# A change to a kernel

A Trainium2 kernel in raw Bass. Each change is traced through the code before it is run; then its result is given, and at the end why.

## The inputs

From the reference program:

~~~python
D_MODEL = 1024
BATCH = 1
SEQ = 512
DEPTH = 2
GRID_W = 64
CTX_LEN = 256
D_MIX = D_MODEL
MLSTM_HEADS = 4
MLSTM_WIDTH = D_MIX // 2
MLSTM_HD = MLSTM_WIDTH // MLSTM_HEADS
MLSTM_CHUNK = 64
SHORT_CONV = 3
N_GATES = 4 * MLSTM_HEADS
FOURIER_HEADS = 4
FOURIER_WIDTH = D_MIX // 4
FOURIER_HD = FOURIER_WIDTH // FOURIER_HEADS
CONV_WIDTH = D_MIX - MLSTM_WIDTH - FOURIER_WIDTH
CONV_K = 31
D_FF = 4 * D_MODEL
Q_OFF = 0
K_OFF = MLSTM_WIDTH
V_OFF = 2 * MLSTM_WIDTH
O_OFF = 3 * MLSTM_WIDTH
G_OFF = 4 * MLSTM_WIDTH
MLSTM_COLS = 4 * MLSTM_WIDTH + N_GATES
F_OFF = MLSTM_COLS
C_OFF = F_OFF + FOURIER_WIDTH
P_IN = C_OFF + 2 * CONV_WIDTH
EPS = 1e-6
POS_BASE = 10000.0
DEPTH_2 = 1
HEAD_DIM = 64
NSA_HEADS = 8
NSA_KV_HEADS = 2
NSA_GROUP = NSA_HEADS // NSA_KV_HEADS
NSA_WIDTH = NSA_HEADS * HEAD_DIM
KV_WIDTH = NSA_KV_HEADS * HEAD_DIM
N_BRANCH = 3
CMP_LEN = 32
CMP_STRIDE = 16
SEL_BLOCK = 64
SEL_TOPK = 16
WINDOW = 512
FORCE_SCORE = 1e4
POOL_WINDOWS = (2, 4, 8, 16)
def setup_inputs(seed=0):
    out = dict(first_inputs(seed))
    for name, value in second_inputs(seed + 1).items():
        if name != "x":
            out[name + "_2"] = value
    return out
def setup_inputs(seed=0):
    import zlib
    import numpy as np
    out = dict(_drawn_inputs(seed))
    spreads = {}
    factors = {'b_conv_ln': 2.997, 'cmp_pos_k_2': 2.774}
    for name, (base, spread) in spreads.items():
        noise = np.random.default_rng([zlib.crc32(name.encode()), seed]).standard_normal(out[name].shape)
        drawn = base * np.exp(spread * noise) if base else spread * noise
        out[name] = __import__('jax').numpy.asarray(drawn.astype(out[name].dtype))
    for name, factor in factors.items():
        out[name] = (out[name] * factor).astype(out[name].dtype)
    return out
~~~

## The kernel

This version passes the check below. Parts that the changes do not touch are left out, as marked.

~~~python
from contextlib import ExitStack
import numpy as np
import concourse.bass as bass
from concourse import mybir
F32 = mybir.dt.float32
F32R = mybir.dt.float32r
I32 = mybir.dt.int32
ALU = mybir.AluOpType
ACT = mybir.ActivationFunctionType
AXX = mybir.AxisListType.X
P = 128
D = 1024
KC = D // P
TX, TC = 512, 256
T = TX + TC
# ... lines 16 to 25 left out
UNITS = [("nsa", c, g, tb) for c in range(4) for tb in range(4) for g in range(2)]
UNITS += [("mem", c, g, tb) for c in range(2) for tb in range(4) for g in range(2)]
# ... lines 28 to 37 left out
def column_offsets():
    at, n = {}, 0
    for layer in range(LAYERS):
        for name, k in LAYER_COLS:
            at[name, layer] = n
            n += k
    for name, k in LAST_COLS:
        at[name] = n
        n += k
    return at, n
COL, NCOL = column_offsets()
# ... lines 49 to 70 left out
CONSTS = [("ident", P), ("ones", P), ("ones64", P), ("rope_turn", P), ("dft_chan", 256), ("hide_t_lt_s", P),
          ("hide_t_gt_s", P), ("hide_s_gt_t", P), ("cmp_hide", 128), ("head_rows", 512), ("rope_freq", 1),
          ("eps", 1), ("pool_inv", 2), ("pool_first", 32), ("cond_pick", 2)]
def const_offsets():
    at, n = {}, 0
    for name, k in CONSTS:
        at[name] = (n, k)
        n += k
    return at, n
CONST, NCONST = const_offsets()
# ... lines 81 to 86 left out
    def up(self, signal=None):
        signal = signal or self.step
        signal.made += 1
        self.last = (signal.sem, signal.made)
        return signal.sem, 1
    def own(self):
        return self.last
    def next(self, signal, n=1):
        self.seen[signal] = self.seen.get(signal, 0) + n
        return signal.sem, self.seen[signal]
def pt_layout():
    at, n = {}, 0
    for d in range(2):
        for s in range(6):
            for group in ((0, 1, 2, 3), (4, 5)):
                for tb in group:
# ... lines 103 to 108 left out
                    if seen:
                        at[d, s, tb] = n
                        n += P
    return at, n
# ... lines 113 to 127 left out
def build(nc, a):
    with ExitStack() as ctx:
# ... lines 130 to 141 left out
        with nc.sbuf_tensor("X", [P, KC, T], F32) as X, nc.sbuf_tensor("H", [P, KC * T], F32) as H, \
                nc.sbuf_tensor("R", [P, 21528], F32) as R, nc.sbuf_tensor("ring", [P, SLOTS * SLOT], F32) as ring, \
                nc.sbuf_tensor("tmp", [P, 2 * T], F32) as tmp, nc.sbuf_tensor("sq", [P, T], F32) as sq, \
                nc.sbuf_tensor("adarow", [P, 2, P], F32) as adarow, \
                nc.sbuf_tensor("spare", [P, T], F32) as spare:
            pass
        rounded = [("X", 0, KC * T), ("H", 0, KC * T), ("R", 0, KC * T), ("R", KC * T, 24 + KC * T),
                   ("R", 24 + 2 * KC * T, KC * T), ("R", 24 + 3 * KC * T, 4 * T), ("ring", 0, SLOT),
                   ("ring", SLOT, 2 * SLOT), ("tmp", 0, 2 * T), ("sq", 0, T), ("adarow", 0, 2 * P),
                   ("spare", 0, T)]
        rounded = {(name, at): sb(f"{name}_rounded_{at}", [P, n], F32R) for name, at, n in rounded}
        psum = ctx.enter_context(nc.psum_tensor("psum", [P, 8, 512], F32))
        def part(buf, at, *shape):
            n = int(np.prod(shape))
            v = buf[:, at:at + n]
# ... lines 157 to 163 left out
        def rounded_part(name, at, *shape):
            first = max(a for n, a in rounded if n == name and a <= at)
            return part(rounded[name, first], at - first, *shape)
# ... lines 167 to 191 left out
        MLP_LO = [part(R, 18456 + k * T, T) for k in range(4)] + [part(tmp, k * T, T) for k in range(2)]
        MLP_LO += [sq[:, :], spare[:, :]]
        MLP_LO_R = [rounded_part("R", 18456 + k * T, T) for k in range(4)]
        MLP_LO_R += [rounded_part("tmp", k * T, T) for k in range(2)]
# ... lines 196 to 198 left out
        GR = part(tmp, 0, 2, T)
# ... lines 200 to 216 left out
        CMP, CMPT = part(H, 4096, 2, 4, 4, 32), part(H, 5120, 8, P)
# ... lines 218 to 220 left out
        def const(name):
            at, n = CONST[name]
            return con[:, at:at + n]
        def col(name, i=0, layer=None, n=1):
            at = COL[name if layer is None else (name, layer)] + i
            return cols[:, at:at + n]
        ident, ones, ones64, rope_turn = (const(n) for n in ("ident", "ones", "ones64", "rope_turn"))
        eps = const("eps")
        pe_step, dve_step, act_step = signal("pe_step"), signal("dve_step"), signal("act_step")
        pe_tile_for = {"dve": signal("pe_tile_for_dve"), "act": signal("pe_tile_for_act")}
        dve_bank_free, act_bank_free = signal("dve_bank_free"), signal("act_bank_free")
        bank_free = {"dve": dve_bank_free, "act": act_bank_free}
        dve_ready_pe, act_ready_pe = signal("dve_ready_for_pe"), signal("act_ready_for_pe")
        dve_ready_act, act_ready_dve = signal("dve_ready_for_act"), signal("act_ready_for_dve")
# ... lines 235 to 241 left out
        dve_cmp_probs = signal("dve_compressed_probabilities_ready")
# ... lines 243 to 259 left out
        bank_turn = [(b, None, 0) for b in range(6)]
# ... lines 261 to 266 left out
        def keys_seen(u):
            kind, _, _, tb = UNITS[u]
            return (TC, 1) if kind == "mem" else ((tb + 1) * P, 2)
        heads = [(Q2[:, c, :], TX, "g_q_nsa_2", slice(0, TX)) for c in range(4)]
        heads += [(KS, TX, "g_k_slc_2", slice(0, TX))]
        heads += [(MK[:, c, :], TC, "g_k_mem_2", None) for c in range(2)]
        heads += [(KW, TX, "g_k_win_2", slice(0, TX))]
        heads += [(KCMP, NCMP, "g_k_cmp_2", slice(31, TX, 16))]
        heads += [(QM[:, c, :], TX, "g_q_mem_2", None) for c in range(2)]
        step_after = ["k_raw", "v_raw", "ks", "vs", "mem", "kw", "vw", "zn", "k_cmp", "zm0", "zm1"]
# ... lines 277 to 281 left out
        def _(pe):
# ... lines 283 to 301 left out
            def tile(reader, turn=bank_turn):
                n, who, count = turn.pop(0)
                if who:
                    pe.wait_ge(bank_free[who].sem, count)
                tiles[reader].append(n)
                frees[reader] += 1
                turn.append((n, reader, frees[reader]))
                return psum[:, n]
# ... lines 310 to 385 left out
            def layer_program(layer):
# ... lines 387 to 395 left out
                def up(k):
                    return H_HI_R[:, k, :]
# ... lines 398 to 404 left out
                for m in (2, 0, 3, 1):
                    project_split(win("conv", m), streams, up, low, "act" if m >= 2 else "dve",
                                  dve_ready_pe if m == 2 else None)
# ... lines 408 to 424 left out
                pe.wait_ge(*w.next(dve_ready_pe))
                b = tile("dve")
                for i in range(6):
                    for d in range(2):
                        for e in range(2):
                            o = ((e * 6 + i) * 2 + d) * 4
                            mm = pe.matmul(b[:, o:o + 4], ROWS[0:4, 2 * d + e, i * P:i * P + P], ident[0:4, 0:4],
                                           start=True, stop=True)
                mm.then_inc(*w.up(pe_tile_for["dve"]))
                pe.wait_ge(*w.next(dve_ready_pe))
# ... lines 435 to 449 left out
                pe.wait_ge(*w.next(dve_ready_pe))
# ... lines 451 to 457 left out
                banks = [tile("dve") for _ in range(2)]
                for i in range(4):
                    wt = raw(a["dft_x"][:, i * UNIT:(i + 1) * UNIT])
                    for c in range(2):
                        for cs in range(2):
                            mm = pe.matmul(banks[c][:, 0:TX], FA[:, i, c, cs, :], wt[:, cs * TX:(cs + 1) * TX],
# ... lines 464 to 477 left out
                for hd in range(HEADS):
# ... lines 479 to 498 left out
                    pe.wait_ge(*w.next(dve_ready_pe))
                    for d in range(2):
                        for g in ((0, 1, 2), (3, 4, 5)) if both else ((0, 1, 2), (3,)):
                            b = tile("dve")
                            for i, tb in enumerate(g):
                                keys = [s for s in (4, 5, 0, 1, 2, 3) if pt_at(d, s, tb) is not None]
                                for n, s in enumerate(keys):
                                    at = pt_at(d, s, tb)
                                    mm = pe.matmul(b[:, i * 129:i * 129 + 129], PT[:, at:at + P], V[:, s, hd, :],
# ... lines 508 to 511 left out
                for hd in range(HEADS):
                    pe.wait_ge(*w.next(dve_ready_pe))
                    for g in ((0, 1, 2, 3), (4, 5)) if both else ((0, 1, 2, 3),):
                        b = tile("dve")
                        for i, tb in enumerate(g):
                            mm = pe.transpose(b[:, i * P:i * P + P], HS[:, tb, hd, :], ident)
                        mm.then_inc(*w.up(pe_tile_for["dve"]))
                for m in range(KC):
                    project_split(a["w_out"][layer, :, m * P:m * P + P], streams, up, mixed_low, "dve",
                                  dve_ready_pe if m == 0 else None, order=[4, 5, 6, 7, 0, 1, 2, 3])
# ... lines 522 to 528 left out
                for q in range(QUARTERS):
                    for m in range(KC):
                        c0 = (q * KC + m) * P
                        project_split(a["w_mlp1"][layer, :, c0:c0 + P], streams, up,
                                      lambda k: MLP_LO_R[k], "act",
                                      dve_ready_pe if q == m == 0 else None)
                        if both:
                            ada_step()
                    for m in range(KC):
                        project_split(a["w_mlp2"][layer, q * D:(q + 1) * D, m * P:m * P + P], streams,
                                      lambda k: HID_HI_R[:, k, :], lambda k: HID_LO_R[:, k, :], "dve",
                                      dve_ready_pe if m == 0 else None)
                        if both and (q < QUARTERS - 1 or m == 0):
                            ada_step(more=q < QUARTERS - 1)
                        if q == QUARTERS - 1 and m >= 2:
                            norm_step(m - 2, streams, KC)
                    marks["hid_read", layer, q] = units[-1][1]
                marks["mlp", layer] = units[-1][1]
                norm_step(6, streams, KC)
                norm_step(7, streams, KC)
            def panel_raw(src, width):
                n = len(panels)
                panels.append([src, 0, width, None])
                pe.wait_ge(slot_loaded[n % SLOTS], 16 * (n // SLOTS + 1))
                return part(ring, n % SLOTS * SLOT, SLOT)
            pe.wait_ge(s_first, 48)
            pe.wait_ge(*w.next(act_ready_pe))
            for layer in range(LAYERS):
                layer_program(layer)
# ... lines 558 to 568 stand in the diff
                    z, n = heads[i - 2][0:2]
                    pe.matmul(tile("dve")[:, 0:n], rope_turn, z, start=True,
                              stop=True).then_inc(*w.up(pe_tile_for["dve"]))
            def after(what):
                if what in step_after:
                    head_step(step_after.index(what))
            chunks = [["q"] * 4, ["k_raw", "v_raw", "ks"], ["kw"], ["zn", "z", "z", "z"], ["vp", "vp", "zp", "zp"],
                      ["qm", "qm", "zm0", "zm1"]]
            for i, (c0, n) in enumerate(PANELS2):
                wt = panel(a["w_in_2"][0, :, c0:c0 + n], KC, n)
                for m, what in enumerate(chunks[i]):
                    project(wt, m, [X_COLS], h, list(range(KC)), "act", dve_ready_pe if i == m == 0 else None)
                    after(what)
                if i == 1:
                    by_token(wt, range(4), 384, 128, h, "act")
                    after("vs")
                if i == 2:
# ... lines 586 to 596 left out
                if i == 3:
                    for j, win in enumerate((KWIN, VWIN)):
                        pe.wait_ge(*w.next(dve_ready_pe))
# ... lines 600 to 610 left out
                    b = tile("act")
                    for tb in range(4):
                        mm = pe.matmul(b[32 * tb:32 * tb + NCMP, 0:P], HIDV, wt[:, 1, :], start=True, stop=True)
                    mm.then_inc(*w.up(pe_tile_for["act"]))
                    small_panel = len(panels) - 1
                    after("k_cmp")
                if i == 1:
                    pe.wait_ge(*w.next(dve_ready_pe, KC))
                    wt = panel(a["w_mem_kv_2"][0], KC, 512)
                    for m in range(2):
                        project(wt, m, [(0, TC)], lambda k: MEM[:, k, :], list(range(KC)), "act")
                    by_token(wt, range(2), 256, 256, lambda k: MEM[:, k, :], "act")
                    panel_done()
                    after("mem")
            wt = part(ring, small_panel % SLOTS * SLOT, 4, P)
            for c in range(2):
                pe.wait_ge(*w.next(dve_ready_pe))
# ... lines 628 to 635 stand in the diff
                    pe.wait_ge(bank_free[who].sem, count)
            turned_banks, result_banks = [(4, None, 0), (5, None, 0)], [(6, None, 0), (7, None, 0)]
            def scores(u):
                kind, c, g, tb = UNITS[u]
                lo, hi = 64 * g, 64 * g + 64
                n, _ = keys_seen(u)
                if kind == "mem":
                    q, keys = QM[lo:hi, c, tb * P:tb * P + P], [MK[lo:hi, c, :]]
                else:
                    q, keys = Q2[lo:hi, c, tb * P:tb * P + P], [KS[lo:hi, 0:n], KW[lo:hi, 0:n]]
                if u >= 2:
                    pe.wait_ge(*w.next(act_scores_read))
                first = 2 * (u % 2)
                tiles["dve"].append(first)
                for j, k in enumerate(keys):
                    mm = pe.matmul(psum[:, first + j, 0:n], q, k, start=True, stop=True)
                mm.then_inc(*w.up(pe_tile_for["dve"]))
            def turn(u):
                pe.wait_ge(*w.next(dve_ready_pe))
                n, branches = keys_seen(u)
                for j in range(branches):
                    b = tile("act", turn=turned_banks)
# ... lines 658 to 661 left out
            def values(u):
                pe.wait_ge(*w.next(act_ready_pe))
                kind, c, g, tb = UNITS[u]
# ... lines 665 to 667 left out
                else:
                    v = [(VCMP[:, tb, lo:hi], CMPT[:, 4 * g + c, :])]
                    v += [(VS[:, i, lo:hi], PROBT[:, u % 2, i, :]) for i in range(tb + 1)]
                    v += [(VW[:, i, lo:hi], PROBT[:, u % 2, 4 + i, :]) for i in range(tb + 1)]
                b = tile("dve", turn=result_banks)
                for i, (vi, probs) in enumerate(v):
                    mm = pe.matmul(b[lo:hi, 0:P], vi, probs, start=i == 0, stop=i == len(v) - 1)
                mm.then_inc(*w.up(pe_tile_for["dve"]))
            pe.wait_ge(*w.next(dve_ready_pe))
            scores(0)
            scores(1)
            for g in range(2):
                b = tile("dve", turn=result_banks)
                for c in range(4):
                    for tb in range(4):
                        o = 32 * (4 * c + tb)
# ... lines 684 to 700 stand in the diff
            pe.wait_ge(*w.next(dve_ready_pe))
            for half in range(2):
                wt = panel(a["w_out_2"][0, :, half * 512:(half + 1) * 512], KC, 512)
                for m in range(4):
                    project(wt, m, [X_COLS], lambda k: Y[:, k, :], list(range(KC)), "dve")
                panel_done()
        @block.vector
        def _(dve):
            w = Worker(dve_step)
            st = iter(tiles["dve"])
            def tile():
                return psum[:, next(st)]
            def recip_rs(c0, n):
                dve.wait_ge(*w.next(act_ready_dve))
                dve.reciprocal(rs[:, c0:c0 + n], rs[:, c0:c0 + n]).then_inc(*w.up())
            def apply_norm_split(streams, layer, gslot, section, low, low_rounded):
# ... lines 717 to 719 left out
                for k in range(KC + 1):
                    if k < KC:
                        for s, (c0, n) in enumerate(streams):
# ... lines 723 to 725 left out
                            ins.then_inc(*w.up(dve_ready_act if s == len(streams) - 1 else None))
                    if k:
                        dve.wait_ge(*w.next(act_ready_dve))
                        for s, (c0, n) in enumerate(streams):
# ... lines 730 to 734 left out
                            ins.then_inc(*w.up(dve_ready_pe if s == len(streams) - 1 else None))
# ... lines 736 to 752 left out
            def residual(streams, gslot, of_layer=None):
# ... lines 754 to 756 left out
                for k in range(KC):
# ... lines 758 to 763 left out
                    dve.tensor_tensor(X[:, k, 0:n], X[:, k, 0:n], ACC[:, k, 0:n], ALU.add).then_inc(*w.up(dve_ready_act))
                    marks["x", of_layer, k] = w.last
            def layer_program(layer):
# ... lines 767 to 779 left out
                for m in range(2):
                    for s, (c0, n) in enumerate(streams):
# ... lines 782 to 788 left out
                        dve.sem_inc(*w.up(dve_ready_act))
# ... lines 790 to 795 left out
                dve.sem_inc(*w.up(dve_ready_sp))
# ... lines 797 to 838 left out
                for d in range(2):
# ... lines 840 to 858 left out
                    dve.tensor_tensor(f_row, f_row, GR[0:4, d, :],
                                      ALU.add).then_inc(*w.up(dve_ready_act if d == 1 else None))
# ... lines 861 to 866 left out
                dve.sem_inc(*w.up(dve_ready_pe))
# ... lines 868 to 873 left out
                dve.sem_inc(*w.up(dve_ready_pe))
# ... lines 875 to 885 left out
                dve.sem_inc(*w.up(dve_ready_act))
# ... lines 887 to 889 left out
                for k in range(2):
                    dve.tensor_tensor(M2[:, 2 + k, 0:tn], CV[:, k, 0:tn], rs[:, 0:tn],
                                      ALU.mult).then_inc(*w.up(dve_ready_act))
                dve.wait_ge(*w.own())
                dve.sem_inc(*w.up(dve_ready_pe))
# ... lines 895 to 903 left out
                for hd in range(HEADS):
                    dve.wait_ge(*w.next(act_ready_dve, 2 * len(streams)))
                    for s, d, lo, hi, t0, at in blocks:
                        if t0 == 0 and s >= 4:
                            continue
                        wv = PT[:, at:at + hi - lo]
# ... lines 910 to 914 left out
                        dve.tensor_tensor(wv[:, o:o + P], wv[:, o:o + P], hide,
                                          ALU.add).then_inc(*w.up(dve_ready_act))
                    for s, d, lo, hi, t0, at in blocks:
# ... lines 918 to 923 left out
                        wv = PT[:, at:at + hi - lo]
# ... lines 925 to 929 left out
                    dve.sem_inc(*w.up(dve_ready_pe))
# ... lines 931 to 959 left out
                    dve.sem_inc(*w.up(dve_ready_act))
# ... lines 961 to 969 left out
                dve.sem_inc(*w.up(dve_ready_act))
# ... lines 971 to 974 left out
                for hd in range(HEADS):
# ... lines 976 to 980 left out
                    dve.sem_inc(*w.up(dve_ready_pe))
                dve.wait_ge(*w.next(act_ready_dve))
                def lower(k):
                    dve.wait_ge(*w.next(act_ready_dve))
                    dve.tensor_tensor(mixed_low(k)[:, 0:tn], mixed(k)[:, 0:tn], H_HI_R[:, k, 0:tn].bitcast(F32),
                                      ALU.subtract).then_inc(*w.up(dve_ready_pe))
                for k in range(4, KC):
                    lower(k)
                for hd in range(HEADS + 1):
                    if hd < HEADS:
# ... lines 991 to 997 left out
                        dve.sem_inc(*w.up(dve_ready_act))
# ... lines 999 to 1013 left out
                for q in range(QUARTERS):
                    for k in range(KC):
# ... lines 1016 to 1021 left out
                        dve.tensor_tensor(HID_LO_R[:, k, 0:tn], low, hi.bitcast(F32),
                                          ALU.subtract).then_inc(*w.up(dve_ready_pe))
# ... lines 1024 to 1053 left out
            dve.sem_inc(*w.up(dve_ready_act))
# ... lines 1055 to 1059 left out
            dve.sem_inc(*w.up(dve_ready_sp))
            recip_rs(*X_COLS)
            dve.wait_ge(*w.own())
            for k in range(KC):
                dve.scalar_tensor_tensor(out=Hc[:, k, 0:TX], in0=X[:, k, 0:TX], scalar=col("g_norm_2", k),
                                               in1=rs[:, 0:TX], op0=ALU.mult, op1=ALU.mult).then_inc(*w.up(dve_ready_pe))
# ... lines 1066 to 1076 left out
            dve.tensor_scalar(SIN, SIN, PI_BELOW, -PI_BELOW, ALU.min, ALU.max).then_inc(*w.up(dve_ready_act))
            recip_rs(TX, TC)
            dve.wait_ge(*w.own())
            for k in range(KC):
                dve.scalar_tensor_tensor(out=MEM[:, k, :], in0=MEM[:, k, :], scalar=col("g_mem_2", k),
                                               in1=rs[:, TX:T], op0=ALU.mult, op1=ALU.mult).then_inc(*w.up(dve_ready_pe))
# ... lines 1083 to 1086 left out
            def head_step(i):
                if 1 <= i <= len(heads):
                    z, n, gain, rotary = heads[i - 1]
                    root = (rs, sq)[(i - 1) % 2][:, 0:n]
                    dve.wait_ge(*w.next(act_ready_dve))
                    dve.reciprocal(root, root).then_inc(*w.up())
                    dve.wait_ge(*w.own())
                    dve.scalar_tensor_tensor(out=z, in0=z, scalar=col(gain), in1=root, op0=ALU.mult,
                                             op1=ALU.mult).then_inc(*w.up())
                    dve.wait_ge(*w.own())
                    dve.sem_inc(*w.up(dve_ready_act))
                    if rotary:
                        dve.sem_inc(*w.up(dve_head_ready))
                if i >= 2 and heads[i - 2][3]:
                    z, n, _, sl = heads[i - 2]
                    dve.wait_ge(*w.next(pe_tile_for["dve"]))
                    b = tile()
                    t0, t1 = POOLT[:, 0, 0:n], POOLT[:, 1, 0:n]
                    dve.tensor_tensor(t0, z, COS[:, sl], ALU.mult).then_inc(*w.up())
                    dve.tensor_tensor(t1, b[:, 0:n], SIN[:, sl], ALU.mult).then_inc(*w.up(dve_bank_free))
                    dve.wait_ge(*w.own())
                    dve.tensor_tensor(z, t0, t1, ALU.add).then_inc(*w.up())
            head_step(0)
            head_step(1)
            dve.wait_ge(*w.next(act_ready_dve))
            for raw, win, pos in ((KRAW, KWIN, "cmp_pos_k_2"), (VRAW, VWIN, "cmp_pos_v_2")):
# ... lines 1113 to 1118 left out
                dve.sem_inc(*w.up(dve_ready_pe))
            for i in range(2, 9):
                head_step(i)
            dve.wait_ge(*w.next(act_ready_dve))
            for c in range(2):
# ... lines 1124 to 1126 left out
                    if sh == (2, 8)[c]:
                        where[0], lo = cur, 64
                    nxt = POOLT[:, i % 2, :]
                    dve.wait_ge(*w.own())
                    dve.tensor_tensor(nxt[lo:, sh:TX], cur[lo:, sh:TX], cur[lo:, 0:TX - sh], ALU.add).then_inc(*w.up())
                    dve.tensor_copy(nxt[lo:, 0:sh], cur[lo:, 0:sh]).then_inc(*w.up())
                    cur = nxt
                for lo, res in ((0, where[0]), (64, cur)):
                    r = res[lo:lo + 64, :]
                    dve.wait_ge(*w.own())
                    dve.tensor_tensor(r[:, 0:16], r[:, 0:16], const("pool_first")[lo:lo + 64, 16 * c:16 * c + 16],
                                            ALU.mult).then_inc(*w.up())
                    dve.wait_ge(*w.own())
                    vp = VP[lo:lo + 64, c, :]
                    dve.scalar_tensor_tensor(out=vp, in0=r, scalar=const("pool_inv")[lo:lo + 64, c:c + 1],
                                                   in1=vp, op0=ALU.mult, op1=ALU.subtract).then_inc(*w.up())
                dve.wait_ge(*w.own())
# ... lines 1144 to 1158 stand in the diff
                dve.wait_ge(*w.next(pe_tile_for["dve"]))
                first = next(st)
                if branches == 2:
                    for j in range(2):
                        b = psum[:, first + j, n - P:n]
                        dve.tensor_tensor(b, b, const("hide_s_gt_t"), ALU.add).then_inc(*w.up())
                    dve.wait_ge(*w.own())
                dve.tensor_reduce(small[:, o:o + branches], psum[:, first:first + branches, 0:n], AXX,
                                  ALU.max).then_inc(*w.up())
                dve.wait_ge(*w.own())
                dve.tensor_scalar(small[:, o + 4:o + 4 + branches], small[:, o:o + branches], -SCALE, None,
                                  ALU.mult).then_inc(*w.up(dve_ready_act))
            def over_sums(u):
                kind, c, g, tb = UNITS[u]
                n, branches = keys_seen(u)
                o = 16 * (u % 2) + 8
                dve.wait_ge(*w.next(act_ready_dve))
                den = small[:, o:o + branches]
                dve.reciprocal(den, den).then_inc(*w.up())
                dve.wait_ge(*w.own())
                if kind == "nsa":
                    hd = 4 * g + c
                    dve.tensor_tensor(den, den, GATE[:, tb, 3 * hd + 1:3 * hd + 3], ALU.mult).then_inc(*w.up())
                    dve.wait_ge(*w.own())
                for j in range(branches):
                    dve.tensor_scalar(DIAG[:, u % 2, j, :], ident, den[:, j:j + 1], None,
                                      ALU.mult).then_inc(*w.up(dve_ready_pe if j == branches - 1 else None))
            def gated(u):
                kind, c, g, tb = UNITS[u]
                lo, hi = 64 * g, 64 * g + 64
                z, k = (ZN, c) if kind == "nsa" else (ZM, 6 + c)
                dve.wait_ge(*w.next(pe_tile_for["dve"]))
                b = tile()
                dve.tensor_tensor(Y[lo:hi, k, tb * P:tb * P + P], b[lo:hi, 0:P], z[lo:hi, c, tb * P:tb * P + P],
# ... lines 1193 to 1198 stand in the diff
            hidden = const("cmp_hide")[:, 0:4 * NCMP].rearrange("p (t n) -> p t n", t=4)
            dve.memset(CMP.rearrange("p g c t n -> p (g c t n)"), 0.0).then_inc(*w.up())
            dve.wait_ge(*w.own())
            for g in range(2):
                dve.wait_ge(*w.next(pe_tile_for["dve"]))
                b = tile().rearrange("p (c t n) -> p c t n", c=4, t=4)
                for c in range(4):
                    ins = dve.tensor_tensor(CMP[:, g, c, :, 0:NCMP], b[:, c, :, 0:NCMP], hidden, ALU.add)
                    if c < 3:
                        ins.then_inc(*w.up())
                ins.then_inc(*w.up(dve_bank_free))
            seen = CMP.rearrange("p g c t n -> p (g c t) n")[:, :, 0:NCMP]
            dve.wait_ge(*w.own())
            dve.tensor_reduce(small[:, 32:64], seen, AXX, ALU.max).then_inc(*w.up())
            dve.wait_ge(*w.own())
            dve.tensor_scalar(small[:, 32:64], small[:, 32:64], -BIG / 10, None, ALU.max).then_inc(*w.up())
            dve.wait_ge(*w.own())
            dve.tensor_tensor(seen, seen, small[:, 32:64].unsqueeze(2).to_broadcast([P, 32, NCMP]),
                              ALU.subtract).then_inc(*w.up(dve_cmp_ready))
            dve.wait_ge(*w.next(act_cmp_ready))
            dve.tensor_reduce(small[:, 64:96], seen, AXX, ALU.add).then_inc(*w.up())
            dve.wait_ge(*w.own())
            dve.tensor_scalar(small[:, 64:96], small[:, 64:96], TINY, None, ALU.max).then_inc(*w.up())
            dve.wait_ge(*w.own())
            dve.reciprocal(small[:, 64:96], small[:, 64:96]).then_inc(*w.up())
            dve.wait_ge(*w.own())
            for g in range(2):
                dve.tensor_tensor(total[:, g], total[:, g], gates[:, g, :, :, 0], ALU.mult).then_inc(*w.up())
            dve.wait_ge(*w.own())
            dve.tensor_tensor(seen, seen, small[:, 64:96].unsqueeze(2).to_broadcast([P, 32, NCMP]),
                              ALU.mult).then_inc(*w.up(dve_cmp_probs))
# ... lines 1230 to 1236 stand in the diff
            dve.wait_ge(*w.own())
            dve.sem_inc(*w.up(dve_ready_pe))
            for k in range(KC):
                dve.wait_ge(*w.next(pe_tile_for["dve"]))
                b = tile()
                dve.tensor_tensor(X[:, k, 0:TX], b[:, 0:TX], X[:, k, 0:TX], ALU.add).then_inc(*w.up(dve_bank_free))
            dve.wait_ge(*w.own())
            dve.sem_inc(*w.up(dve_ready_sp))
        @block.scalar
        def _(act):
            w = Worker(act_step)
            st = iter(tiles["act"])
            def tile():
                return psum[:, next(st)]
            def squares(src, streams, each=False, rounding=False):
                n = sum(q[1] for q in streams)
                for k in range(KC):
                    if each:
                        act.wait_ge(*w.next(dve_ready_act))
# ... lines 1256 to 1265 left out
            def roots(streams, count):
                for i, (c0, n) in enumerate(streams):
# ... lines 1268 to 1271 left out
                    act.sem_inc(*w.up(act_ready_dve))
            steps = iter(ADA_STEPS)
            def ada_step():
# ... lines 1275 to 1279 left out
                act.copy(adarow[:, j % 2, :], b[:, 0:P]).then_inc(*w.up(act_bank_free))
                act.wait_ge(*w.own())
                act.sem_inc(*w.up(act_row_ready))
            def uppers(streams, layer, section, low):
                for k in range(KC):
                    if layer == section == 0 and 1 <= k < SPLITS:
                        round_unit()
                    act.wait_ge(*w.next(dve_ready_act))
# ... lines 1288 to 1294 left out
            def round_unit():
# ... lines 1296 to 1302 left out
                act.copy(W_R[:, slot, 0, :], WHOLE[n % RAWS]).then_inc(*w.up(act_ready_pool))
            def layer_program(layer):
# ... lines 1305 to 1315 left out
                for m in range(2):
                    for s, (c0, n) in enumerate(streams):
                        if m:
                            act.wait_ge(*w.next(dve_ready_act))
                        act.wait_ge(*w.next(pe_tile_for["act"]))
                        b = tile()
                        act.activation(Hs_gate(s, n), b[:, 0:n], ACT.Sigmoid).then_inc(*w.up(act_bank_free))
                        act.wait_ge(*w.own())
                        act.sem_inc(*w.up(act_ready_dve))
                    round_unit()
                    round_unit()
                act.wait_ge(*w.next(dve_ready_act, len(streams)))
                round_unit()
                for m in range(2):
                    for c0, n in streams:
                        act.wait_ge(*w.next(pe_tile_for["act"]))
                        b = tile()
                        act.copy(FZ[:, m, c0:c0 + n], b[:, 0:n]).then_inc(*w.up(act_bank_free))
# ... lines 1334 to 1349 left out
                act.wait_ge(*w.next(dve_ready_act))
# ... lines 1351 to 1356 left out
                for i in range(2):
                    for tb in range(6):
                        act.wait_ge(*w.next(pe_tile_for["act"]))
                        b = tile()
                        act.copy(V[:, tb, 2 * i:2 * i + 2, 0:128],
                                 b[:, 0:256].rearrange("p (h e) -> p h e", h=2)).then_inc(*w.up(act_bank_free))
                act.wait_ge(*w.next(dve_ready_act))
# ... lines 1364 to 1366 left out
                for k in range(2):
                    act.wait_ge(*w.next(dve_ready_act))
                    act.activation(M2[:, 2 + k, 0:tn], M2[:, 2 + k, 0:tn], ACT.Silu,
                                   scale=col("g_conv_ln", k, layer), bias=col("b_conv_ln", k, layer)).then_inc(*w.up())
                def gate_chunk(m):
                    for c0, n in streams:
                        act.wait_ge(*w.next(pe_tile_for["act"]))
                        b = tile()
                        act.copy(O[:, m, c0:c0 + n], b[:, 0:n]).then_inc(*w.up(act_bank_free))
                loads.extend(("direct", next(direct_turns)) for _ in range(5 if both else 4))
                for i in range(6 if both else 4):
                    act.wait_ge(*w.next(pe_tile_for["act"]))
                    b = tile()
                    act.copy(FA[:, i], b[:, 0:512].rearrange("p (c s e) -> p c s e", c=2,
                                                             s=2)).then_inc(*w.up(act_bank_free))
                act.wait_ge(*w.own())
                act.sem_inc(*w.up(act_ready_pe))
                round_unit()
                av = acol[:, 0:48].rearrange("p (i d h) -> p i d h", i=6, d=2)
                for hd in range(HEADS):
                    if hd:
                        act.wait_ge(*w.next(dve_ready_act))
                    for d in range(2):
                        for c0, n in streams:
                            act.wait_ge(*w.next(pe_tile_for["act"]))
                            b = tile()
                            act.copy(g_rows(d)[:, c0:c0 + n], b[:, 0:n]).then_inc(*w.up(act_bank_free))
                            act.wait_ge(*w.own())
                            act.sem_inc(*w.up(act_ready_dve))
                    for s, d, lo, hi, t0, at in pt_blocks(both):
                        wv = PT[:, at:at + hi - lo]
# ... lines 1398 to 1400 left out
                        else:
                            act.wait_ge(*w.next(dve_ready_act))
# ... lines 1403 to 1411 left out
                act.wait_ge(*w.next(dve_ready_act))
                act.wait_ge(*w.next(dve_ready_act))
# ... lines 1414 to 1417 left out
                act.sem_inc(*w.up(act_ready_dve))
                for k in range(4, KC):
                    act.copy(H_HI_R[:, k, 0:tn], mixed(k)[:, 0:tn]).then_inc(*w.up(act_ready_dve))
# ... lines 1421 to 1423 left out
                for hd in range(HEADS):
                    act.wait_ge(*w.next(dve_ready_act))
                    act.copy(H_HI_R[:, hd, 0:tn], mixed(hd)[:, 0:tn]).then_inc(*w.up(act_ready_dve))
# ... lines 1427 to 1435 left out
                for q in range(QUARTERS):
                    if q:
                        act.wait_ge(*marks["hid_read", layer, q - 1])
                    for k in range(2 * KC):
                        if k < KC:
                            for c0, cn in streams:
                                act.wait_ge(*w.next(pe_tile_for["act"]))
                                b = tile()
                                act.activation(HID_LO[:, k, c0:c0 + cn], b[:, 0:cn],
                                               ACT.Relu).then_inc(*w.up(act_bank_free))
                            act.wait_ge(*w.own())
                            act.sem_inc(*w.up(act_ready_dve))
# ... lines 1448 to 1456 left out
            act.wait_ge(*w.next(dve_ready_act))
# ... lines 1458 to 1464 left out
            def head_step(i):
                if i < len(heads):
                    z, n = heads[i][0:2]
                    act.wait_ge(*w.own())
                    act.activation(tmp[:, (i % 2) * TX:(i % 2) * TX + n], z, ACT.Square).then_inc(*w.up(act_head_square))
                if 1 <= i <= len(heads):
                    if i >= 3:
                        act.wait_ge(*w.next(dve_ready_act))
                    n = heads[i - 1][1]
                    act.wait_ge(*w.next(pe_tile_for["act"]))
                    b = tile()
                    act.activation((rs, sq)[(i - 1) % 2][:, 0:n], b[:, 0:n], ACT.Sqrt,
                                   bias=eps).then_inc(*w.up(act_bank_free))
                    act.wait_ge(*w.own())
                    act.sem_inc(*w.up(act_ready_dve))
            def after(what):
                if what in step_after:
                    head_step(step_after.index(what))
            def into(dst, func=ACT.Copy, n=TX):
                act.wait_ge(*w.next(pe_tile_for["act"]))
                b = tile()
                act.activation(dst, b[:, 0:n], func).then_inc(*w.up(act_bank_free))
# ... lines 1487 to 1489 left out
            act.wait_ge(*w.next(dve_ready_act))
# ... lines 1491 to 1498 left out
            act.sem_inc(*w.up(act_ready_dve))
# ... lines 1500 to 1510 left out
            for i in range(4):
                act.wait_ge(*w.next(pe_tile_for["act"]))
                b = tile()
                act.copy(VW[:, i, :], b[:, 0:P]).then_inc(*w.up())
                act.activation(GATE[:, i, :], b[:, P:P + 24], ACT.Sigmoid).then_inc(*w.up(act_bank_free))
# ... lines 1516 to 1523 left out
            act.sem_inc(*w.up(act_ready_pe))
# ... lines 1525 to 1527 left out
            act.activation(VCMP, ident.unsqueeze(1).to_broadcast([P, 4, P]), ACT.Copy,
                           scale=0.0).then_inc(*w.up())
            act.wait_ge(*w.own())
            for i in range(4):
                rows = slice(32 * i, 32 * i + NCMP)
                ins = act.copy(VCMP[rows, i, :], b[rows, 0:P])
                if i < 3:
                    ins.then_inc(*w.up())
            ins.then_inc(*w.up(act_bank_free))
            act.wait_ge(*w.own())
            after("k_cmp")
            for c in range(2):
                into(VP[:, c, :])
            act.wait_ge(*w.own())
            act.sem_inc(*w.up(act_ready_dve))
            for c in range(2):
                into(ZP[:, c, :], ACT.Silu)
            for c in range(2):
                into(QM[:, c, :])
# ... lines 1547 to 1555 stand in the diff
                act.wait_ge(*w.next(dve_ready_act))
                first = 2 * (u % 2)
                for j in range(branches):
                    act.activation(PROB[:, u % 2, j, 0:n], psum[:, first + j, 0:n], ACT.Exp, scale=SCALE,
                                   bias=small[:, o + 4 + j:o + 5 + j],
                                   accum_out=small[:, o + 8 + j:o + 9 + j]).then_inc(*w.up(act_scores_read if j == branches - 1 else None))
                act.wait_ge(*w.own())
                act.sem_inc(*w.up(act_ready_dve))
            def turned(u):
                n, branches = keys_seen(u)
                for j in range(branches):
                    act.wait_ge(*w.next(pe_tile_for["act"]))
                    b = tile()
                    act.copy(PROBT[:, u % 2, 4 * j:4 * j + n // P, :],
                             b[:, 0:n].rearrange("p (i t) -> p i t", t=P)).then_inc(*w.up(act_bank_free))
                act.wait_ge(*w.own())
# ... lines 1572 to 1588 stand in the diff
            for n in range(len(units)):
                pool.wait_ge(*w.next(act_ready_pool))
                slot = units[n][2] % SPLITS
                pool.tensor_tensor(W_R[:, slot, 1, :], WHOLE[n % RAWS],
                                   W_R[:, slot, 0, :].bitcast(F32), ALU.subtract).then_inc(*w.up(pool_ready_pe))
        @block.sync
        def _(sp):
            w = Worker(None)
            sp.dma_start(cond[:, :, :], a["cond"]).then_inc(s_first, 16)
            sp.dma_start(cols[:, :], a["cols"]).then_inc(s_first, 16)
            sp.dma_start(con[:, :], a["con"]).then_inc(s_first, 16)
            sp.dma_start(X[:, :, 0:TX], a["x"].rearrange("(k p) t -> p k t", p=P)).then_inc(s_x, 16)
            sp.dma_start(X[:, :, TX:T], a["ctx"].rearrange("(k p) t -> p k t", p=P)).then_inc(s_x, 16)
            sp.dma_start(GRID_ROWS, a["grid_rows"]).then_inc(s_pos, 16)
            sp.dma_start(GRID_COLS, a["grid_cols"]).then_inc(s_pos, 16)
            def load(n):
                src, kc, width, _ = panels[n]
# ... lines 1606 to 1664 left out
def constants():
    i, j = np.arange(P)[:, None], np.arange(P)[None, :]
    c = np.zeros((P, NCONST), np.float32)
    def put(name, v):
        at, n = CONST[name]
        v = np.asarray(v)
        c[:v.shape[0], at:at + v.shape[1]] = v
    put("ident", np.eye(P))
    put("ones", np.ones((P, P)))
    put("ones64", (i // 64 == j // 64) / 64.0)
    turn = np.zeros((P, P))
    for g in (0, 64):
        for k in range(8):
            turn[g + 8 + k, g + k] = -1.0
            turn[g + k, g + 8 + k] = 1.0
    put("rope_turn", turn)
# ... lines 1681 to 1720 left out
def columns(inputs):
    out = np.zeros((P, NCOL), np.float32)
    def put(at, v):
        v = np.asarray(v, np.float32).reshape(-1, P).T
        out[:, at:at + v.shape[1]] = v
# ... lines 1726 to 1792 left out
~~~

## The check

Each version is built for the chip and then run in the instruction-level simulator with its race detector on. The run must end, and the outputs must be finite and agree with the reference within bounds. A version can fail by a data race, a semaphore race, a deadlock, NaN or inf, wrong values, a read of memory that it has not written, or a refusal by the build. The simulator fills memory that was never written with NaN and refuses most reads of bytes that still belong to an earlier tile.

## Change 1, to the kernel above

~~~diff
--- before.py
+++ after.py
@@ -558,11 +558,11 @@
             norm_sum([X_COLS])
             def h(k):
                 return Hc[:, k, :]
-            def head_step(i):
+            def head_step(i, banks=bank_turn):
                 if 1 <= i <= len(heads):
                     pe.wait_ge(*w.next(act_head_square))
                     n, at = heads[i - 1][1], (i - 1) % 2 * TX
-                    pe.matmul(tile("act")[:, 0:n], ones64, tmp[:, at:at + n], start=True,
+                    pe.matmul(tile("act", banks)[:, 0:n], ones64, tmp[:, at:at + n], start=True,
                               stop=True).then_inc(*w.up(pe_tile_for["act"]))
                 if i >= 2 and heads[i - 2][3]:
                     pe.wait_ge(*w.next(dve_head_ready))
@@ -628,8 +628,6 @@
                 b = tile("dve")
                 pe.matmul(b[:, 0:TX], wt[:, 2 + c, :], VP[:, c, :], start=True, stop=True).then_inc(*w.up(pe_tile_for["dve"]))
             panels[small_panel][3] = w.last
-            for i in range(len(step_after), len(heads) + 2):
-                head_step(i)
             pe.wait_ge(act_norm_read.sem, norm_reads[0])
             for _, who, count in bank_turn:
                 if who:
@@ -684,17 +682,19 @@
                         mm = pe.matmul(b[:, o:o + NCMP], Q2[64 * g:64 * g + 64, c, tb * P:tb * P + P],
                                        KCMP[64 * g:64 * g + 64, :], start=True, stop=True)
                 mm.then_inc(*w.up(pe_tile_for["dve"]))
-            pe.wait_ge(*w.next(dve_cmp_probs))
-            for g in range(2):
-                b = tile("act", turn=turned_banks)
-                for c in range(4):
-                    mm = pe.transpose(b[:, c * P:c * P + P], CMP[:, g, c, :, :].rearrange("p t n -> p (t n)"), ident)
-                mm.then_inc(*w.up(pe_tile_for["act"]))
+            head_step(len(heads), turned_banks)
             for u in range(len(UNITS) + 3):
                 if 2 <= u < len(UNITS):
                     scores(u)
                 if 0 <= u - 2 < len(UNITS):
                     turn(u - 2)
+                if u == 2:
+                    pe.wait_ge(*w.next(dve_cmp_probs))
+                    for g in range(2):
+                        b = tile("act", turn=turned_banks)
+                        for c in range(4):
+                            mm = pe.transpose(b[:, c * P:c * P + P], CMP[:, g, c, :, :].rearrange("p t n -> p (t n)"), ident)
+                        mm.then_inc(*w.up(pe_tile_for["act"]))
                 if 0 <= u - 3:
                     values(u - 3)
             bank_turn[:] = [(b, None, 0) for b in range(8)]
@@ -1144,15 +1144,13 @@
                 dve.sem_inc(*w.up(dve_ready_pe))
             for i in range(9, len(step_after)):
                 head_step(i)
+            dve.wait_ge(*w.own())
+            dve.sem_inc(*w.up(dve_ready_pe))
             for c in range(2):
                 dve.wait_ge(*w.next(pe_tile_for["dve"]))
                 b = tile()
                 dve.scalar_tensor_tensor(out=Y[:, 4 + c, :], in0=b[:, 0:TX], scalar=col("pool_scale_2", c),
                                               in1=ZP[:, c, :], op0=ALU.mult, op1=ALU.mult).then_inc(*w.up(dve_bank_free))
-            for i in range(len(step_after), len(heads) + 2):
-                head_step(i)
-            dve.wait_ge(*w.own())
-            dve.sem_inc(*w.up(dve_ready_pe))
             def highest(u):
                 n, branches = keys_seen(u)
                 o = 16 * (u % 2)
@@ -1193,6 +1191,8 @@
                                        ALU.mult).then_inc(*w.up(dve_bank_free))
             highest(0)
             highest(1)
+            head_step(len(heads))
+            over_sums(0)
             top = small[:, 32:64].rearrange("p (g c t) -> p g c t", g=2, c=4)
             total = small[:, 64:96].rearrange("p (g c t) -> p g c t", g=2, c=4)
             gates = GATE.rearrange("p t (g c j) -> p g c t j", g=2, c=4)
@@ -1230,7 +1230,7 @@
             for u in range(len(UNITS) + 3):
                 if 2 <= u < len(UNITS):
                     highest(u)
-                if 0 <= u - 1 < len(UNITS):
+                if 1 <= u - 1 < len(UNITS):
                     over_sums(u - 1)
                 if 0 <= u - 3:
                     gated(u - 3)
@@ -1547,9 +1547,8 @@
             for c in range(2):
                 into(ZM[:, c, :], ACT.Silu)
                 after(f"zm{c}")
-            for i in range(len(step_after), len(heads) + 2):
-                head_step(i)
-            act.wait_ge(*w.next(dve_ready_act, 2))
+            head_step(len(heads))
+            act.wait_ge(*w.next(dve_ready_act))
             def exps(u):
                 n, branches = keys_seen(u)
                 o = 16 * (u % 2)
@@ -1572,17 +1571,19 @@
                 act.sem_inc(*w.up(act_ready_pe))
             exps(0)
             exps(1)
+            act.wait_ge(*w.next(dve_ready_act))
             act.wait_ge(*w.next(dve_cmp_ready))
             seen = CMP.rearrange("p g c t n -> p (g c t) n")[:, :, 0:NCMP]
             act.activation(seen, seen, ACT.Exp, scale=SCALE).then_inc(*w.up(act_cmp_ready))
-            for g in range(2):
-                act.wait_ge(*w.next(pe_tile_for["act"]))
-                b = tile()
-                act.copy(CMPT[:, 4 * g:4 * g + 4, :], b[:, :].rearrange("p (c t) -> p c t", c=4)).then_inc(*w.up(act_bank_free))
             for u in range(2, len(UNITS) + 2):
                 turned(u - 2)
                 if u < len(UNITS):
                     exps(u)
+                if u == 2:
+                    for g in range(2):
+                        act.wait_ge(*w.next(pe_tile_for["act"]))
+                        b = tile()
+                        act.copy(CMPT[:, 4 * g:4 * g + 4, :], b[:, :].rearrange("p (c t) -> p c t", c=4)).then_inc(*w.up(act_bank_free))
         @block.gpsimd
         def _(pool):
             w = Worker(None)
~~~

### Trace

1. The hunks in diff order.
 - PE `head_step` gains a `banks` argument for its "act" tile.
 - PE drops `for i in range(len(step_after), len(heads) + 2)`, which stood before the bank wait.
 - PE adds `head_step(len(heads), turned_banks)` after the compressed scores. The CMP transposes move into trip u == 2, after `turn(0)`.
 - DVE sends its `dve_ready_pe` before the pool output and loses the tail head steps there.
 - DVE adds `head_step(len(heads))` and `over_sums(0)` after `highest(1)`; the loop then starts over_sums at unit 1.
 - ACT runs `head_step(len(heads))`, waits for one `dve_ready_act` instead of two, and adds one wait after `exps(1)`.
 - ACT copies CMPT in trip u == 2, after `turned(0)` and `exps(2)`.

2. Trip counts of the tail. `heads` holds 4+1+2+1+1+2 = 11 entries and `step_after` holds 11 names, so the old range was i = 11 and 12. At i = 12 the first branch fails (12 > 11), and `heads[10][3]` is None, so nothing is emitted. At i = 11 only the first branch runs, since `heads[9][3]` is None. One call with 11 therefore emits the same work: QM[:, 1].

3. Which bank does the moved square-sum take? `turned_banks` starts as (4, None), (5, None), so it takes 4 with no wait inside `tile`. Earlier users of 4 and 5 are covered by the loop over `bank_turn` with `pe.wait_ge(bank_free[who].sem, count)`, which still precedes the scores. Those frees include the DVE pool outputs and the last ACT reads, and neither needs the moved matmul. Closed.

4. Order of "act" tiles.
 - PE appends head 4, turn(0) 5 and 4, CMP 5 and 4, turn(1) 5 and 4.
 - ACT takes the head tile, `turned(0)` two, CMPT two, `turned(1)` two.
 - Both lists match, and so do the `pe_tile_for["act"]` counts. The `act_bank_free` increments follow the same order: with F frees before, the head gives F+1, turned(0) F+2 and F+3, CMPT F+4 and F+5.

5. Order of "dve" tiles. PE makes pool two, scores(0) first = 0, scores(1) first = 2, the compressed pair in 6 and 7, then scores(2). DVE takes pool two, highest(0), highest(1), no tile in head_step(11) or over_sums, the compressed pair, then highest(2). These match.

6. `dve_ready_act` counts. ACT head_step(i) waits from i = 3, so head_step(11) takes the ninth head signal, from DVE head_step(9). The single wait takes the tenth, from DVE head_step(10). exps(0) and exps(1) take the eleventh and twelfth, which highest(0) and highest(1) send. The added wait takes the thirteenth, from DVE head_step(11). exps(2) takes the fourteenth, from highest(2). Every wait meets its intended increment. All come from DVE, whose queue the Trainium skill (PSUM page) gives as strict FIFO, and `dve.wait_ge(*w.own())` stands before the head's `sem_inc`.

7. `act_ready_dve` counts. ACT sends head 11, exps(0), exps(1). DVE takes head_step(11), over_sums(0), then over_sums(1) at u = 2. The condition `1 <= u - 1` drops unit 0 exactly once, and its last trip is still u = 48 for unit 47.

8. Can the new order form a cycle? ACT stops in head_step(11) until PE's matmul in bank 4. PE reaches it after scores(0), scores(1) and the compressed scores; these need no exps, because `if u >= 2` guards `act_scores_read` and banks 6 and 7 carry None. PE also waits for `act_head_square`, sent by ACT head_step(10), earlier on ACT. The first PE wait before scores(0) is met by DVE's early signal. DVE runs highest(0) and highest(1) and then waits for ACT's root. No cycle.

9. Trip u = 2. PE issues scores(2), which needs exps(0)'s read; that needs only highest(0) and ACT past the head. `turn(0)` needs over_sums(0), and its second tile, bank 4, needs F+1. CMP then waits for `dve_cmp_probs`, sent before DVE's loop; it needs `act_cmp_ready`, which needs the thirteenth signal, already sent. The CMP tiles need F+2 and F+3 from turned(0). exps(2) on ACT needs highest(2), whose scores were issued before CMP. All advance.

10. Is CMPT written before `values(0)` reads it? `values(0)` waits for `act_ready_pe`, and turned(0) ends with `act.sem_inc(*w.up(act_ready_pe))`, now before the CMPT copies. That wait alone does not cover them, so this is the serious suspicion. At u = 3 PE first runs scores(3) and turn(1). Unit 1 is ("nsa", 0, 1, 0), with two branches. Its first tile reuses bank 5 and waits for F+4, the completion of the g = 0 copy. Its second reuses bank 4 and waits for F+5, the g = 1 copy. Only then does PE issue `values(0)`. The increments ride on the copies, and the skill's PSUM page says that engine-attached updates fire on completion. The head's odd tile makes the banks start at 5 but does not alter this coverage. Closed.

11. Does the early `dve_ready_pe` cover its reads? DVE head_step(10) ends by rotating KCMP: `dve.tensor_tensor(z, t0, t1, ALU.add).then_inc(*w.up())`. The moved `dve.wait_ge(*w.own())` names that add, so KCMP is finished; Q2, KS and KW were finished earlier. QM[:, 1] is not, but the first mem score is unit 32. PE has by then passed turn(0), whose signal from over_sums(0) follows head_step(11)'s own wait after the multiply. Closed. Y[:, 4:6] is read only by the output projection, behind the later own wait and signal.

12. Buffers of the delayed head. PE reads tmp[:, 0:512], written by ACT's head_step(10) square. ACT writes rs only after that tile. DVE reads rs and QM after the ACT signal. Meanwhile exps(0) and exps(1) write PROB and small columns 8-9 and 24-25 while DVE may still use rs. The PROB and rs layouts are in left-out lines; the printed lines show no overlap. small columns 0-5 and 16-21 from highest are disjoint from the accumulators.

13. over_sums(0) early. It reads small[8:10] behind `dve.wait_ge(*w.next(act_ready_dve))`, and GATE, which ACT wrote well before. It writes DIAG[:, 0], whose first reader, turn(0), waits. small[32:96] is separate. exps(2), which rewrites small[8:10], waits for highest(2), issued after over_sums(0) and its own wait.

14. PSUM conflicts. Scores(2) enters banks 0 and 1 after exps(0), which itself followed highest(0). Bank 4 passes from head to turn to CMP by frees. ACT reading 4 while DVE reads 6 and 7 touches different banks. The new matmul has the old operands and 512 fp32 columns, within a bank.

15. No fault follows from the printed lines. The riskiest access is the `values(0)` read of CMPT, which the bank waits in turn(1) order rather than `act_ready_pe`. What remains open is a hidden alias of PROB with rs. The forecast is that the change passes.

Verdict before the run: it passes the check (chance of passing: 88 in 100).

### Result

The version passed the check.

## Why change 1 passed

A near version failed with a data race:

~~~text
PsumBankConflict: PSUM bank conflict (core 0): PE WRITE(psum) and the earlier DVE READ(psum) both use PSUM bank 0, partitions 0-31, and nothing orders them: the earlier instruction is DVE instruction #1666 and engine PE is only synchronized with DVE instructions through #1663.
Prior Instruction I-14508 : DVE TensorReduce wait:S[dve_step]>=1016 out=[dt.float32@small_set:[[96, 128], [1, 2]]] in=[dt.float32@psum_set:[[4096, 128], [512, 2], [1, 128]]] op=AluOpType.max axis=AxisListType.X  update:S[dve_step]++1
[cut]
~~~

From that version to this one:

~~~diff
--- before.py
+++ after.py
@@ -559,9 +559,9 @@
             def h(k):
                 return Hc[:, k, :]
-            def head_step(i):
+            def head_step(i, banks=bank_turn):
                 if 1 <= i <= len(heads):
                     pe.wait_ge(*w.next(act_head_square))
                     n, at = heads[i - 1][1], (i - 1) % 2 * TX
-                    pe.matmul(tile("act")[:, 0:n], ones64, tmp[:, at:at + n], start=True,
+                    pe.matmul(tile("act", banks)[:, 0:n], ones64, tmp[:, at:at + n], start=True,
                               stop=True).then_inc(*w.up(pe_tile_for["act"]))
                 if i >= 2 and heads[i - 2][3]:
@@ -683,5 +683,5 @@
                                        KCMP[64 * g:64 * g + 64, :], start=True, stop=True)
                 mm.then_inc(*w.up(pe_tile_for["dve"]))
-            head_step(len(heads))
+            head_step(len(heads), turned_banks)
             for u in range(len(UNITS) + 3):
                 if 2 <= u < len(UNITS):
~~~

The moved square-sum is the riskiest edit. It now runs after `scores(0)` and `scores(1)` have filled banks 0 to 3 and after the compressed scores have gone to 6 and 7. `head_step(len(heads), turned_banks)` with `tile("act", banks)` gives it bank 4. Earlier readers of that bank were drained by the wait over `bank_turn`, and turn(0)'s reuse waits for the head's own free.

The near version called `head_step(len(heads))`, so the tile came from `bank_turn`. That list knows only the old readers' free counts, because `scores` writes `psum[:, first + j, 0:n]` without `tile`. Its bank wait could therefore be met while the scores were live.

The message shows a PE write to bank 0 against a DVE max over two banks of 128 columns. That shape and offset are `highest(0)`: n = 128, two branches. PE was synchronized only through DVE #1663, and the reader is #1666. The PE instruction is cut off; likely it is the square-sum matmul.

The deciding rule is the message's: accesses by two engines to one bank and the same partitions must be ordered. The Trainium skill's page on PSUM agrees, by bank and quadrant. Ordering that one read would not suffice, since `exps(0)` still needs the scores (not run).

On a chip. No chip run of this version is shown, and a pass in the simulator leaves that open.

The trace in hindsight. The forecast was right. Steps 3 and 14 decided it: the moved tile takes bank 4, drained before the scores, and then passes by frees. Step 3 did not ask what `bank_turn` would have given, and step 15 ranked the CMPT read as riskiest, although the near run failed on the bank choice. Step 10's closure holds on recount: turn(1) takes bank 5 after F+4 and bank 4 after F+5, both before `values(0)`. The head-signal counts (ninth to fourteenth) and the last trip u = 48 also recount. Step 12 left a possible alias of PROB with rs to left-out lines; the pass settles that for the simulator only.

To carry over. When a matmul is moved past a point where PSUM banks change from a rotating list to fixed use, check which list its tile is drawn from and whether that list's free counts know of the new users.
